# A change to a kernel

A Trainium2 kernel in Tile for eight cores. Each change is traced through the code before it is run; then its result is given, and at the end why.

## The inputs

From the reference program:

~~~python
D_MODEL = 1024
BATCH = 1
SEQ = 512
DEPTH = 2
N_MIXERS = 2
N_META = 16
N_HEADS = 8
HEAD_DIM = D_MODEL // (2 * N_HEADS)
V_DIM = 2 * HEAD_DIM
CONV_WIDTH = 3
CONV_GROUPS = 8
D_FF = 4 * D_MODEL
Q_BLOCK = 128
RMS_EPS = 1e-6
N_ATTN_LAYERS = (DEPTH + 1) // 2
N_CONV_LAYERS = DEPTH // 2
DEPTH_2 = 1
CHUNK = 64
D_MIX = D_MODEL
D_POOL = D_MIX // 2
POOL_WINDOWS = (2, 4, 8, 16)
N_POOL_GROUPS = len(POOL_WINDOWS)
POOL_GROUP = D_POOL // N_POOL_GROUPS
D_RWKV = D_MIX - D_POOL
RWKV_HEAD = 64
N_RWKV_HEADS = D_RWKV // RWKV_HEAD
DECAY_LORA = 64
AAA_LORA = 64
D_SHIFT = 3 * D_RWKV + DECAY_LORA + AAA_LORA
D_IN = 2 * D_POOL + D_SHIFT + D_RWKV
NORM_EPS = 1e-6
GN_EPS = 64e-5
_drawn_inputs = setup_float32
def setup_float32(seed=0):
    out = dict(first_inputs(seed))
    for name, value in second_inputs(seed + 1).items():
        if name != "x":
            out[name + "_2"] = value
    return out
def setup_float32(seed=0):
    import zlib
    import numpy as np
    out = dict(_drawn_inputs(seed))
    spreads = {}
    factors = {'pool_scale_2': 7.931,
     'a0_2': 6.386,
     'k_k_2': 21.71,
     'k_a_2': 3.415,
     'gn_gain_2': 6.109,
     'gn_bias_2': 28.195}
    for name, (base, spread) in spreads.items():
        noise = np.random.default_rng([zlib.crc32(name.encode()), seed]).standard_normal(out[name].shape)
        drawn = base * np.exp(spread * noise) if base else spread * noise
        out[name] = __import__('jax').numpy.asarray(drawn.astype(out[name].dtype))
    for name, factor in factors.items():
        out[name] = (out[name] * factor).astype(out[name].dtype)
    return out
def setup_inputs():
    return {k: jnp.asarray(v).astype(jnp.bfloat16) for k, v in setup_float32(0).items()}
~~~

## The kernel

This version passes the check below. Parts that the changes do not touch are left out, as marked.

~~~python
import math
import concourse.bass as bass
from concourse import mybir
from concourse.masks import make_identity
from concourse.replica_groups import get_cc_xor_peer_info
BF = mybir.dt.bfloat16
F32 = mybir.dt.float32
U8 = mybir.dt.uint8
AF = mybir.ActivationFunctionType
OP = mybir.AluOpType
AXL = mybir.AxisListType
GROUPS = [list(range(8))]
EPS = 1e-6
GN_EPS = 64e-5
CDEC = math.exp(-0.5)
_ALL = ("core_a", "core_b", "hbm")
def input_shard_spec():
    return {
        "w_up": (None, None, _ALL),
        "w_down": (None, _ALL, None),
    }
def kernel(tc, ins, outs):
    nc = tc.nc
    V, S, G, T, SY = nc.vector, nc.scalar, nc.gpsimd, nc.tensor, nc.sync
    pid = nc.partition_id()
    def after(bi, dep):
        tc.add_manual_dep(bi.ins, dep.ins.name, mybir.DependencyInfo(mybir.DependencyClass.Sync, mybir.DependencyReason.DATA), reason="load gate")
    def bc(ap, shape, axis):
        return ap.unsqueeze(axis).to_broadcast(shape)
    S.preload_act_table_set("natural_log_exp_and_others")
    def nosync(bi, dep):
        tc.add_manual_dep(bi.ins, dep.ins.name, mybir.DependencyInfo(mybir.DependencyClass.NoSync, mybir.DependencyReason.DATA), reason="order")
    def rsq(out, in_, eps, scale=1.0, tmp=None, bias2=None):
        tmp = out if tmp is None else tmp
        n = out.shape[0]
        a = S.activation(out=tmp, in_=in_, func=AF.Ln, bias=eps[0:n], scale=scale)
        if bias2 is None:
            b = S.activation(out=out, in_=tmp, func=AF.Exp, scale=-0.5)
        else:
            b = S.activation(out=out, in_=tmp, func=AF.Exp, scale=-0.5, bias=bias2[0:n])
        return a, b
    with tc.sbuf_pool(name="wts", bufs=1) as W, tc.sbuf_pool(name="per", bufs=1) as P, tc.sbuf_pool(name="rot", bufs=2) as R2:
        win_cm = tc.sbuf_pool(name="win", bufs=1)
        WI = win_cm.__enter__()
        w_in1 = WI.tile([128, 8, 3072], BF, name="w_in1")
        warm = P.tile([128, 128], BF, name="warm")
        V.memset(warm[:], 0.0)
        xt = P.tile([128, 4, 1024], BF, name="xt", tag="ev")
# ... lines 49 to 51 left out
        xm = P.tile([16, 1024], BF, name="xm")
        S.dma_start(out=xm[:], in_=ins["meta_tokens"][:, :])
        wq = P.tile([128, 8, 3, 128], BF, name="wq", tag="dcv")
        for j in range(3):
            SY.dma_start(out=wq[:, :, j, :], in_=ins["w_in"][0, :, bass.ds(pid * 128 + j * 1024, 128)].rearrange("(k p) c -> p k c", p=128))
        vrow = P.tile([128, 128], BF, name="vrow")
        G.memset(vrow[:], 0.0)
        vrow2 = P.tile([128, 128], BF, name="vrow2")
        G.memset(vrow2[:], 0.0)
        S.dma_start(out=vrow[0:64, :], in_=ins["norm_g"].rearrange("l j (k p) -> (l j k) p", p=128))
        S.dma_start(out=vrow[104:105, :], in_=ins["subln_g"][:, :])
        lv = P.tile([128, 256], BF, name="lv")
        S.dma_start(out=lv[:], in_=ins["lambda_params"][0].rearrange("a b -> (a b)").partition_broadcast(128))
# ... lines 65 to 79 left out
        epsc = P.tile([128, 4], F32, name="epsc")
# ... lines 81 to 85 left out
        ident = P.tile([128, 128], BF, name="ident")
        make_identity(nc, ident[:])
        onesD = P.tile([128, 128], BF, name="onesD")
        G.memset(onesD[:], 1.0 / 1024)
        ones128 = P.tile([128, 128], BF, name="ones128")
        G.memset(ones128[:], 1.0 / 128)
        slt = P.tile([128, 8], F32, name="slt")
        for h in range(8):
            G.memset(slt[:, h:h + 1], 8.0 * 2.0 ** -(h + 1))
        slope = P.tile([128, 1], F32, name="slope")
        V.tensor_copy(slope[:], slt[:, bass.ds(pid, 1)])
        bt_i = P.tile([128, 528], F32, name="bt_i", tag="part0")
        G.iota(bt_i[:], pattern=[[1, 528]], base=-400, channel_multiplier=-1, allow_small_or_imprecise_dtypes=True)
        bt = P.tile([128, 528], F32, name="bt", tag="part1")
        hold = []
        bti = V.tensor_scalar(out=bt[:], in0=bt_i[:], scalar1=slope[:], scalar2=None, op0=OP.mult)
        B8 = P.tile([128, 528], F32, name="B8", tag="part2")
        G.affine_select(out=B8[:], in_=bt[:], compare_op=OP.is_ge, fill=-1e30, base=400, pattern=[[-1, 528]], channel_multiplier=1)
        B8m = P.tile([2, 16], F32, name="B8m")
        bmi = P.tile([2, 16], F32, name="bmi")
        G.iota(bmi[:], pattern=[[1, 16]], base=-14, channel_multiplier=-1, allow_small_or_imprecise_dtypes=True)
        bmt = P.tile([2, 16], F32, name="bmt")
        bmti = V.tensor_scalar(out=bmt[:], in0=bmi[:], scalar1=slope[0:2], scalar2=None, op0=OP.mult)
        lastm = G.affine_select(out=B8m[:], in_=bmt[:], compare_op=OP.is_ge, fill=-1e30, base=14, pattern=[[-1, 16]], channel_multiplier=1)
        def load_sq(src, name, **kw):
            w = W.tile([128, 8, 1024], BF, name=name, tag="wo", bufs=2)
            return w
        hres = P.tile([128, 8, 66], F32, name="hres")
        halo = nc.dram_tensor("halo_rows", [8, 2, 1024], BF)
        nosync(G.dma_start(out=halo[0], in_=ins["meta_tokens"][14:16, :]), lastm)
        nosync(G.dma_start(out=halo[1:8], in_=ins["x"][0, 0:448, :].rearrange("(j t) d -> j t d", t=64)[:, 62:64, :]), lastm)
        xo = P.tile([66, 1024], BF, name="xo", tag="maT")
        nosync(G.dma_start(out=xo[2:66, :], in_=ins["x"][0, bass.ds(pid * 64, 64), :]), lastm)
        G.dma_start(out=xo[0:2, :], in_=halo[bass.ds(pid, 1)].rearrange("o t d -> (o t) d"))
        w_out0 = W.tile([128, 8, 1024], BF, name="w_out0", tag="wo", bufs=2)
        SY.dma_start(out=w_out0[:], in_=ins["w_out"][0].rearrange("(k p) c -> p k c", p=128))
        wup0 = W.tile([128, 8, 512], BF, name="wup0", tag="wup")
        SY.dma_start(out=wup0[:], in_=ins["w_up"][0].rearrange("(k p) c -> p k c", p=128))
        wdn0 = W.tile([128, 4, 1024], BF, name="wdn0", tag="wdn")
# ... lines 125 to 127 left out
        hT = P.tile([128, 8, 528], BF, name="hT", tag="rec")
        QK = P.tile([128, 2, 528], BF, name="QK", tag="part3")
        Vt = [P.tile([128, 128], BF, name=f"Vt{t}") for t in range(4)]
        Vm = P.tile([16, 128], BF, name="Vm")
        ob = P.tile([128, 8, 66], BF, name="ob")
        oall = P.tile([128, 8, 66], BF, name="oall")
        vec = P.tile([128, 128], F32, name="vec")
        gs = P.tile([128, 1], F32, name="gs")
        psA_cm = tc.psum_pool(name="psA", bufs=1)
        PS = psA_cm.__enter__()
        def pst(shape=(128, 512), dt=F32, tag="A", bufs=3, name=None):
            return PS.tile(list(shape), dt, name=name or "pst", tag=tag, bufs=bufs)
        pwm = pst()
        def ballast(n, dep=None):
            for _ in range(n):
                mm = T.matmul(pwm[:, 0:128], warm[:], warm[:], start=True, stop=True)
                if dep is not None:
                    nosync(mm, dep)
# ... lines 146 to 151 left out
        ss = P.tile([128, 5], F32, name="ss")
        V.memset(ss[:], 1024.0)
        rs = P.tile([128, 5], F32, name="rs")
        dgs = {}
        for lo, hi, work in ((0, 2, ((0, 0), (1, 1))), (2, 5, ((2, 1), (4, 0), (3, 0)))):
            for t, on_v in work:
                x, n = (xm, 16) if t == 4 else (xts[t], 128)
                if on_v:
                    junkv = R2.tile([128, 1024], BF, name="junkv")
                    V.tensor_tensor_reduce(out=junkv[0:n], in0=x[0:n, :], in1=x[0:n, :], scale=1.0, scalar=0.0, op0=OP.mult, op1=OP.add, accum_out=ss[0:n, t:t + 1])
                else:
                    junk = R2.tile([128, 1024], BF, name="junk")
# ... lines 164 to 167 left out
            for t in range(lo, hi):
                dg = P.tile([128, 128], BF, name=f"dg{t}")
# ... lines 170 to 174 left out
        lpr = P.tile([128, 2, 64], F32, name="lpr")
# ... lines 176 to 178 left out
        lsum = P.tile([128, 2], F32, name="lsum")
        V.tensor_reduce(out=lsum[:], in_=lpr[:], axis=AXL.X, op=OP.add)
        lex = P.tile([128, 2], F32, name="lex")
        S.activation(out=lex[:], in_=lsum[:], func=AF.Exp)
        nlam = P.tile([128, 1], F32, name="nlam")
        V.tensor_scalar(out=nlam[:], in0=lex[:, 1:2], scalar1=lex[:, 0:1], scalar2=-0.2, op0=OP.subtract, op1=OP.add)
# ... lines 185 to 210 left out
        def attend(i):
# ... lines 212 to 215 left out
            sums = R2.tile([128, 2], F32, name="sums")
            nmx = R2.tile([128, 2], F32, name="nmx")
            ps, ds = [], []
            for c in range(2):
                sp = pst(tag="S", bufs=2, name="sp")
                qc, kc = QK[64 * c:64 * c + 64, 0, q0:q0 + nq], QK[64 * c:64 * c + 64, 1]
                tn = R2.tile([128, 528], F32, name="tn")
                acc = nmx[0:nq, c:c + 1]
                if i == 3:
                    spm = pst(name="spm")
                    nmm = R2.tile([128, 1], F32, name="nmm")
# ... lines 227 to 237 left out
                p = R2.tile([128, 528], BF, name=f"p{c}")
                S.activation(out=p[0:nq, 0:16 + nk], in_=tn[0:nq, 0:16 + nk], func=AF.Exp, bias=nmx[0:nq, c:c + 1], scale=-1.0, accum_out=sums[0:nq, c:c + 1])
                ps.append(p)
                rr = R2.tile([128, 1], F32, name=f"rr{c}")
                V.reciprocal(rr[0:nq], sums[0:nq, c:c + 1])
                dd = R2.tile([128, 128], BF, name=f"d{c}")
# ... lines 244 to 252 left out
            am = R2.tile([16, 128], BF, name="am")
            V.tensor_copy(am[:, 0:nq], po[0:16, 256:256 + nq])
            nb = nk // 128
            if nb:
                aT = R2.tile([128, 512], BF, name="aT")
# ... lines 258 to 267 left out
            sq = R2.tile([128, 128], BF, name="sqo")
# ... lines 269 to 274 left out
            rsd = R2.tile([128, 128], F32, name="rsd")
# ... lines 276 to 285 left out
        def tile_qkv(t):
            pq = stageA(xts[t], 128, 16 + 128 * t, t)
            V.tensor_copy(Vt[t][:], pq[:, 256:384])
# ... lines 289 to 303 left out
        def exchange(dst, src, **kw):
            with tc.collective(replica_groups=GROUPS, shared_outs=[dst], sems=1) as cc:
                (recv,) = cc.sems
                inc = cc.remote_dma_broadcast_einops(dst, src, remote_sem=recv, **kw)
                cc.wait_inc(recv, inc, acquire=[dst])
# ... lines 309 to 311 left out
        PS = PS_cm.__enter__()
        def ps1(name="b", dt=F32, w=512):
            return PS.tile([128, w], dt, name=name, tag="B", bufs=8)
        M_ = P
        def stat_rstd(sq, n):
            st = ps1("st")
            for k in range(8):
                T.matmul(st[:, 0:n], onesD[:], sq[:, k, 0:n], start=(k == 0), stop=(k == 7))
            rstd = R2.tile([128, 66], F32, name="rstd")
            rsq(rstd[:, 0:n], st[:, 0:n], eps1)
            return rstd
        def spin(ps, n, dep):
            for _ in range(n):
                mm = T.matmul(ps[:, 384:512], warm[:], warm[:], start=True, stop=True)
                nosync(mm, dep)
        def stats(sqs, n):
            st = ps1("st")
            for k in range(8):
                mm = T.matmul(st[:, 0:n], onesD[:], sqs[k // 4][:, k % 4, 0:n], start=(k == 0), stop=(k == 7))
            rstd = R2.tile([128, 66], F32, name="rstd")
            later["rs"] = rsq(rstd[:, 0:n], st[:, 0:n], eps1)[1]
            return rstd, mm
        def norms(mps, gpost, gpre, n, o, out, spins=(0, 0), each=None, add_only=False):
# ... lines 335 to 339 left out
            else:
                sqs, mgs = [], []
                for q in range(2):
                    sq = R2.tile([128, 4, 66], BF, name=f"sq{q}")
                    mg = R2.tile([128, 4, 66], F32, name=f"mg{q}")
# ... lines 345 to 356 left out
            for q in range(2):
                sq = R2.tile([128, 4, 66], BF, name=f"sq{q}")
                S.activation(out=sq[:, :, 0:n], in_=h3[q], func=AF.Square)
                sqs.append(sq)
            for q in range(2):
                hg = R2.tile([128, 4, 66], F32, name=f"hg{q}")
# ... lines 363 to 371 left out
        def gather(name, n):
            hb = [R2.tile([128, 4, n], BF, name=f"{name}h{q}", bufs=1) for q in range(2)]
            ev = P.tile([128, 2, 8, 4, n], BF, name=name, tag="ev")
            cm = tc.collective(replica_groups=GROUPS, shared_outs=[ev[:]], sems=2)
            cc = cm.__enter__()
            def each(q):
                inc = cc.remote_dma_broadcast_einops(ev[:, q], hb[q][:], remote_sem=cc.sems[q], repeat="R p a f -> S p R a f")
                cc.wait_inc(cc.sems[q], inc, acquire=[ev[:, q]])
                if q == 1:
                    cm.__exit__(None, None, None)
            return [h[:] for h in hb], ev, each
        def proj(w, rhs, n, hook=None):
            mps = []
            for q in range(2):
                pm = ps1("pm")
                for kk in range(4):
                    c = 4 * q + kk
                    for k in range(8):
                        mm = T.matmul(pm[:, kk * n:(kk + 1) * n], w[:, k, c * 128:(c + 1) * 128], rhs(k), start=(k == 0), stop=(k == 7))
                        if hook is not None and c == 0 and k == 0:
                            hook(mm)
                mps.append(pm[:, 0:4 * n].rearrange("p (k n) -> p k n", k=4))
            return mps
        def mlp(wup, wdn, ev, n, l, hooks, hook2, mid=None):
            aT = P.tile([128, 4, 2, 4 * n], BF, name=f"aT{l}", tag="maT")
            pus = [ps1("pu") for _ in range(8)]
            for q in range(2):
                for j in range(4):
                    for hf in range(2):
# ... lines 401 to 408 left out
                        if q == 1:
                            ru = R2.tile([128, 4 * n], BF, name="ru")
                            S.activation(out=ru[:], in_=pu[:, 0:4 * n], func=AF.Relu)
                            V.tensor_tensor(out=aT[:, j, hf, :], in0=ru[:], in1=ru[:], op=OP.mult)
            rec = P.tile([128, 4, 8, 2, n], BF, name=f"rec{l}", tag="rec")
            parts = [P.tile([128, 8, 2, n], BF, name=f"part{l}{g}", tag=f"part{g}") for g in range(4)]
            with tc.collective(replica_groups=GROUPS, shared_outs=[rec[:]], sems=4) as cc:
                for g in range(4):
                    for c in range(2):
                        for hf in range(2):
# ... lines 419 to 426 left out
                            else:
                                S.copy(out=dst, in_=src)
                    inc = cc.remote_dma_broadcast_einops(rec[:, g], parts[g][:], remote_sem=cc.sems[g], rearrange="R p S c f -> S p R c f")
                    cc.wait_inc(cc.sems[g], inc, acquire=[rec[:, g]])
            if mid is not None:
                mid()
            mps = []
# ... lines 434 to 443 left out
        w_out1 = W.tile([128, 8, 1024], BF, name="w_out1", tag="wo", bufs=2)
        def load_win(lo, hi, mm):
            for q in range(lo, hi):
                after(SY.dma_start(out=w_in1[:, q, :], in_=ins["w_in"][1, q * 128:(q + 1) * 128, :]), mm)
        wz = W.tile([128, 8, 576], BF, name="wz")
        lw = P.tile([128, 64], BF, name="lw")
        pw = P.tile([128, 64], BF, name="pw")
        later = {}
        def load_wz(lo, hi, mm):
            wi = ins["w_in_2"][0].rearrange("(k p) c -> p k c", p=128)
            for (c0, wd, off) in ((256, 128, 2560), (0, 64, pid * 64 + 1024), (64, 64, pid * 64 + 1536),
                                  (128, 64, pid * 64 + 2048), (192, 64, pid * 64 + 2688),
                                  (384, 128, (pid // 2) * 128), (512, 64, pid * 64 + 512))[lo:hi]:
                src = wi[:, :, off:off + wd] if isinstance(off, int) else wi[:, :, bass.ds(off, wd)]
                after(SY.dma_start(out=wz[:, :, c0:c0 + wd], in_=src), mm)
        def hook_a(mm):
            later["mm"] = mm
            load_win(6, 8, mm)
            late_vectors(mm)
        def hook_b(mm):
            after(SY.dma_start(out=w_out1[:], in_=ins["w_out"][1].rearrange("(k p) c -> p k c", p=128)), mm)
            later["wup"] = W.tile([128, 8, 512], BF, name="wup1", tag="wup")
            later["wdn"] = W.tile([128, 4, 1024], BF, name="wdn1", tag="wdn")
            after(SY.dma_start(out=later["wup"][:], in_=ins["w_up"][1].rearrange("(k p) c -> p k c", p=128)), mm)
            after(SY.dma_start(out=later["wdn"][:], in_=ins["w_down"][1].rearrange("(k p) c -> p k c", p=128)), mm)
        mps = proj(w_out0, lambda k: oall[:, k, :], 66, hook=lambda mm: load_win(3, 6, mm))
        hb, ev, each = gather("ev0", 66)
        norms(mps, 8, 16, 66, 0, hb, (14, 30), each)
        def mid0():
            pv2 = ps1("pv2", dt=BF, w=1024)
            T.transpose(pv2[:, 0:128], vrow2[:], ident[:])
            V.tensor_copy(vec[:, 64:104], pv2[:, 64:104])
            V.tensor_copy(vec[:, 105:128], pv2[:, 105:128])
            later["dcv"] = P.tile([128, 24, 128], BF, name="dcv", tag="dcv")
            for jk in range(24):
                V.tensor_scalar(out=later["dcv"][:, jk, :], in0=ident[:], scalar1=vec[:, 80 + jk:81 + jk], scalar2=None, op0=OP.mult)
        mps = mlp(wup0, wdn0, ev, 66, 0, hook_a, hook_b, mid0)
        hc = P.tile([128, 8, 66], BF, name="hc")
        norms(mps, 24, 32, 66, 0, [hc[:, 0:4, :], hc[:, 4:8, :]], (14, 10))
        outi = later["out"]
        def vgate(bi):
            nosync(bi, outi)
        def gate(bi):
            after(bi, later["mm"])
        def cmask(name, dt=BF):
            t = P.tile([128, 128], dt, name=name)
            return t
        bones = P.tile([128, 128], BF, name="bones")
        gate(G.memset(bones[:], 0.0))
        gate(G.memset(bones[0:64, 0:64], 1.0))
        gate(G.memset(bones[64:128, 64:128], 1.0))
        b64 = P.tile([128, 128], BF, name="b64")
        gate(G.tensor_scalar(out=b64[:], in0=bones[:], scalar1=1.0 / 64, scalar2=None, op0=OP.mult))
        cent = P.tile([128, 128], BF, name="cent")
        G.tensor_tensor(out=cent[:], in0=ident[:], in1=b64[:], op=OP.subtract)
        rkm = P.tile([128, 128], BF, name="rkm")
        gate(G.tensor_scalar(out=rkm[:], in0=bones[:], scalar1=vec[:, 112:113], scalar2=0.5, op0=OP.mult, op1=OP.mult))
        I32 = mybir.dt.int32
        pi = R2.tile([128, 64], I32, name="pi")
        gate(G.iota(pi[:], pattern=[[0, 64]], base=0, channel_multiplier=1))
        vgate(V.tensor_scalar(out=pi[:], in0=pi[:], scalar1=63, scalar2=None, op0=OP.bitwise_and))
        fi = R2.tile([128, 64], I32, name="fi")
        gate(G.iota(fi[:], pattern=[[1, 64]], base=0, channel_multiplier=0))
        xi = R2.tile([128, 64], I32, name="xi")
        vgate(V.tensor_tensor(out=xi[:], in0=pi[:], in1=fi[:], op=OP.bitwise_xor))
        mk = P.tile([128, 5, 64], BF, name="mk")
        for j, op in enumerate((OP.is_gt, OP.is_lt, OP.is_le, OP.is_lt, OP.is_le)):
            vgate(V.tensor_tensor(out=mk[:, j, :], in0=pi[:], in1=fi[:], op=op))
        i64 = P.tile([128, 64], BF, name="i64")
        vgate(V.tensor_tensor(out=i64[:], in0=pi[:], in1=fi[:], op=OP.is_equal))
        lmask = []
        for lb in range(6):
            ybm = R2.tile([128, 64], I32, name="ybm")
            vgate(V.tensor_scalar(out=ybm[:], in0=xi[:], scalar1=lb, scalar2=None, op0=OP.logical_shift_right))
            lm = P.tile([128, 2, 64], U8, name=f"lm{lb}")
            vgate(V.scalar_tensor_tensor(out=lm[:], in0=ybm[:].unsqueeze(1).to_broadcast([128, 2, 64]), scalar=1.0, in1=mk[:, 0:2, :], op0=OP.is_equal, op1=OP.mult))
            lmask.append(lm)
        smask = P.tile([128, 256], F32, name="smask")
        gate(G.memset(smask[:], 1.0))
        gate(G.memset(smask[:].rearrange("p (c t) -> p c t", t=64)[:, :, 0:1], 0.0))
        ptab = P.tile([128, 8, 5], F32, name="ptab")
# ... lines 525 to 529 left out
        pcol = P.tile([128, 5], F32, name="pcol")
        vgate(V.tensor_copy(pcol[:], ptab[:, bass.ds(pid, 1), :].rearrange("p o c -> p (o c)")))
        cnt = P.tile([128, 16], F32, name="cnt")
        gate(G.iota(cnt[:], pattern=[[1, 16]], base=1, channel_multiplier=0, allow_small_or_imprecise_dtypes=True))
        rcnt = P.tile([128, 17], F32, name="rcnt")
        vgate(V.tensor_scalar(out=rcnt[:, 0:16], in0=cnt[:], scalar1=pcol[:, 4:5], scalar2=None, op0=OP.min))
        vgate(V.tensor_copy(rcnt[:, 16:17], pcol[:, 4:5]))
        vgate(V.reciprocal(rcnt[:], rcnt[:]))
        dI = P.tile([128, 144], F32, name="dI")
        gate(G.iota(dI[:], pattern=[[1, 144]], base=0, channel_multiplier=-1, allow_small_or_imprecise_dtypes=True))
        bw = P.tile([128, 144], F32, name="bw")
        vgate(V.tensor_scalar(out=bw[:], in0=dI[:], scalar1=pcol[:, 4:5], scalar2=None, op0=OP.is_lt))
        vgate(V.scalar_tensor_tensor(out=bw[:], in0=dI[:], scalar=0.0, in1=bw[:], op0=OP.is_ge, op1=OP.mult))
        BM = P.tile([128, 144], BF, name="BM")
        vgate(V.tensor_scalar(out=BM[:, 128:144], in0=bw[:, 128:144], scalar1=rcnt[:, 16:17], scalar2=None, op0=OP.mult))
        vgate(V.scalar_tensor_tensor(out=BM[:, 0:128], in0=bw[:, 0:128], scalar=rcnt[:, 16:17], in1=ident[:], op0=OP.mult, op1=OP.subtract))
        B0 = P.tile([128, 128], BF, name="B0")
        vgate(V.tensor_tensor(out=bw[:, 0:16], in0=bw[:, 0:16], in1=rcnt[:, 0:16], op=OP.mult))
        vgate(V.tensor_tensor(out=B0[:, 0:16], in0=bw[:, 0:16], in1=ident[:, 0:16], op=OP.subtract))
        vgate(V.tensor_copy(B0[:, 16:128], BM[:, 16:128]))
        v2 = P.tile([128, 10], F32, name="v2")
        vgate(V.tensor_scalar(out=v2[:, 0:3], in0=vec[:, 105:108], scalar1=-1.0, scalar2=1.0, op0=OP.mult, op1=OP.add))
        vgate(V.tensor_scalar(out=v2[:, 7:10], in0=vec[:, 113:116], scalar1=0.5, scalar2=None, op0=OP.mult))
        vgate(V.tensor_scalar(out=v2[:, 3:5], in0=vec[:, 108:110], scalar1=0.5, scalar2=None, op0=OP.mult))
        vgate(V.tensor_scalar(out=v2[:, 5:6], in0=vec[:, 111:112], scalar1=0.5, scalar2=None, op0=OP.mult))
        vgate(V.tensor_scalar(out=v2[:, 6:7], in0=vec[:, 111:112], scalar1=-0.5, scalar2=1.0, op0=OP.mult, op1=OP.add))
        wup1, wdn1 = later["wup"], later["wdn"]
        w2 = W.tile([128, 8, 1024], BF, name="w2", tag="wo", bufs=2)
        def load_w2(hh, mm):
            after(SY.dma_start(out=w2[64 * hh:64 * hh + 64], in_=ins["w_out_2"][0, 512 * hh:512 * hh + 512, :].rearrange("(r p) c -> p r c", p=64)), mm)
        def hook_d(mm):
            load_wz(0, 7, mm)
            after(SY.dma_start(out=lw[0:64, :], in_=ins["w_up_2"][0, :, bass.ds(pid * 64, 64)]), mm)
            after(SY.dma_start(out=lw[64:128, :], in_=ins["a_up_2"][0, :, bass.ds(pid * 64, 64)]), mm)
            after(SY.dma_start(out=pw[:], in_=ins["pool_w_2"][0, bass.ds(pid // 2, 1), :, bass.ds((pid % 2) * 64, 64)].rearrange("o c d -> (o c) d")), mm)
        by = P.tile([128, 8, 64], BF, name="by")
        for q in range(2):
# ... lines 567 to 574 left out
            cs = R2.tile([128, 4, 66], BF, name="cs")
            S.copy(out=cs[:], in_=pcs[0])
            cu = R2.tile([128, 4, 66], BF, name="cu")
            V.tensor_tensor(out=cu[:], in0=pcs[1], in1=cs[:], op=OP.mult)
            bs = R2.tile([128, 4, 64], BF, name="bs")
            S.copy(out=bs[:], in_=pcs[2][:, :, 2:66])
            py = ps1("py")
            for kk in range(4):
                c = 4 * q + kk
                for j in range(3):
                    T.matmul(py[:, kk * 64:(kk + 1) * 64], later["dcv"][:, j * 8 + c, :], cu[:, kk, j:j + 64], start=(j == 0), stop=(j == 2))
            V.tensor_tensor(out=by[:, 4 * q:4 * q + 4, :], in0=py[:, 0:256].rearrange("p (k n) -> p k n", k=4), in1=bs[:], op=OP.mult)
        win_cm.__exit__(None, None, None)
        late_cm = tc.sbuf_pool(name="late", bufs=1, reuse_waits="tile")
        LT = late_cm.__enter__()
        mps = proj(w_out1, lambda k: by[:, k, :], 64)
        hb, ev, each = gather("ev1", 64)
        norms(mps, 40, 48, 64, 2, hb, (14, 30), each)
        mps = mlp(wup1, wdn1, ev, 64, 1, hook_d, lambda mm: None)
        hb, ev, each = gather("ev2", 64)
        norms(mps, 56, 64, 64, 2, hb, (14, 30), each)
        pre0 = S.preload_act_table_set("exp_and_others")
        nosync(pre0, later["rs"])
        X = P.tile([128, 4, 2, 64], BF, name="X")
        G.tensor_copy(X[:].rearrange("p a b t -> p (a b) t"), i64[:].unsqueeze(1).to_broadcast([128, 8, 64]))
        allo = P.tile([128, 8, 512], BF, name="allo", tag="rec")
        G.memset(allo[:].rearrange("p a b -> p (a b)").bitcast(F32), 0.0)
        def zpart(pz, c0, m, qs):
            for q in qs:
                for k in range(4):
                    later["zmm"] = T.matmul(pz[0:m, :], wz[:, 4 * q + k, c0:c0 + m], ev[:, q, :, k, :], start=(q == 0 and k == 0), stop=(q == 1 and k == 3))
        def shifted(pz, idx):
            zs = R2.tile([128, 513], BF, name="zs")
            G.memset(zs[:, 0:1], 0.0)
            nosync(S.activation(out=zs[:, 1:513], in_=pz[:], func=AF.Copy, scale=vec[:, 105 + idx:106 + idx]), pre0)
            return zs
        def chunked(ap, hh):
            return ap.rearrange("p (s two t) -> p s two t", two=2, t=64)[:, :, hh, :]
        def shift_split(pz, zs, idx, dst, row):
            for hh in range(2):
                V.scalar_tensor_tensor(out=dst[64 * hh:64 * hh + 64].rearrange("p (s t) -> p s t", t=64), in0=chunked(pz[row:row + 64, :], hh), scalar=v2[row:row + 64, idx:idx + 1],
                                       in1=chunked(zs[row:row + 64, 0:512], hh), op0=OP.mult, op1=OP.add)
        def lt(shape, dt, name):
            return LT.tile(shape, dt, name=name)
        rs_, ks_, tgb = [lt([128, 256], F32, n) for n in ("r_s", "k_s", "tgb")]
        vs_ = lt([128, 256], BF, "v_s")
        tanhs = []
        pz3, pz1, pz2, pz5 = [ps1("pz") for _ in range(4)]
        zparts = [(pz3, 256, 128), (pz1, 0, 128), (pz2, 128, 128)]
        for q in range(2):
            for a in zparts:
                zpart(*a, (q,))
        zpart(pz5, 512, 64, (0, 1))
        for hh in range(2):
            load_w2(hh, later["zmm"])
        zs3 = shifted(pz3, 2)
        sh3 = lt([128, 512], BF, "sh3")
        V.scalar_tensor_tensor(out=sh3[:], in0=pz3[:], scalar=v2[:, 2:3], in1=zs3[:, 0:512], op0=OP.mult, op1=OP.add)
        tanhs.append(S.activation(out=sh3[0:64, :], in_=sh3[0:64, :], func=AF.Tanh))
        zs1 = shifted(pz1, 0)
        shift_split(pz1, zs1, 0, ks_, 64)
        plw = ps1("plw")
        pla = ps1("pla")
        for hh in range(2):
            T.matmul(plw[64 * hh:64 * hh + 64, 0:256].rearrange("p (s t) -> p s t", t=64), lw[0:64, :], chunked(sh3[0:64, :], hh), start=True, stop=True)
        for hh in range(2):
            T.matmul(pla[64 * hh:64 * hh + 64, 0:256].rearrange("p (s t) -> p s t", t=64), lw[64:128, :], chunked(sh3[64:128, :], hh), start=True, stop=True)
        thw = lt([128, 256], F32, "thw")
        tanhs.append(S.activation(out=thw[:], in_=plw[:, 0:256], func=AF.Tanh, scale=0.5, bias=v2[:, 3:4]))
        tha = lt([128, 256], F32, "tha")
        tanhs.append(S.activation(out=tha[:], in_=pla[:, 0:256], func=AF.Tanh, scale=0.5, bias=v2[:, 4:5]))
        ksq = lt([128, 256], BF, "ksq")
        S.activation(out=ksq[:], in_=ks_[:], func=AF.Square, scale=vec[:, 110:111])
        pks = ps1("pks")
        T.matmul(pks[:, 0:256], bones[:], ksq[:], start=True, stop=True)
        logw = lt([128, 256], F32, "logw")
        V.tensor_scalar(out=logw[:], in0=thw[:], scalar1=-CDEC / 2, scalar2=-CDEC / 2, op0=OP.mult, op1=OP.add)
        L = lt([128, 256], F32, "Lc")
        V.tensor_tensor_scan(out=L[:], data0=smask[:], data1=logw[:], initial=0.0, op0=OP.mult, op1=OP.add)
        L3 = L[:].rearrange("p (c t) -> p c t", t=64)
        D1 = lt([128, 256], F32, "D1")
        D13 = D1[:].rearrange("p (c t) -> p c t", t=64)
        V.tensor_tensor(out=D13, in0=L3, in1=L3[:, :, 31:32].to_broadcast([128, 4, 64]), op=OP.subtract)
        rn = lt([128, 256], F32, "rn")
        V.tensor_scalar(out=rn[:], in0=pks[:, 0:256], scalar1=1e-24, scalar2=None, op0=OP.max)
        na = lt([128, 256], F32, "na")
        G.tensor_scalar(out=na[:], in0=tha[:], scalar1=-0.5, scalar2=-0.5, op0=OP.mult, op1=OP.add)
        tga = P.tile([64, 512], F32, name="tga", tag="maT")
        for hh in range(2):
            tanhs.append(S.activation(out=tgb[64 * hh:64 * hh + 64].rearrange("p (s t) -> p s t", t=64), in_=chunked(pz2[64:128, :], hh), func=AF.Tanh, scale=0.5))
        tanhs.append(S.activation(out=tga[:], in_=pz5[0:64, :], func=AF.Tanh, scale=0.5))
        pre = S.preload_act_table_set("natural_log_exp_and_others")
        for tt in tanhs:
            nosync(pre, tt)
        la, _ = rsq(rn[:], rn[:], zero1, scale=2.0 ** 20, bias2=ln10)
        nosync(la, pre)
        D3 = lt([128, 256], F32, "D3")
        V.tensor_tensor(out=D3[:], in0=D1[:], in1=logw[:], op=OP.subtract)
        E1, E2, E3 = [lt([128, 256], F32, n) for n in ("E1", "E2", "E3")]
        S.activation(out=E2[:], in_=D1[:], func=AF.Exp, scale=-1.0)
        S.activation(out=E3[:], in_=D3[:], func=AF.Exp)
        nae = lt([128, 256], F32, "nae")
        G.tensor_tensor(out=nae[:], in0=na[:], in1=E2[:], op=OP.mult)
        S.activation(out=E1[:], in_=D1[:], func=AF.Exp)
        AR = lt([128, 2, 256], BF, "AR")
        kk = lt([128, 256], F32, "kk")
        V.scalar_tensor_tensor(out=kk[:], in0=ks_[:], scalar=vec[:, 110:111], in1=rn[:], op0=OP.mult, op1=OP.mult)
        V.tensor_tensor(out=AR[:, 0, :], in0=kk[:], in1=E3[:], op=OP.mult)
        bn = lt([128, 256], BF, "bn")
        V.tensor_tensor(out=bn[:], in0=kk[:], in1=nae[:], op=OP.mult)
        def ch(c):
            return slice(64 * (c % 2), 64 * (c % 2) + 64), c // 2, slice(64 * (c // 2), 64 * (c // 2) + 64)
        CM = lt([128, 4, 5, 64], BF, "CM")
        TOK = lt([128, 4, 5, 64], BF, "TOK")
        WU = lt([128, 4, 2, 64], BF, "WU")
        for sl in range(4):
            pn = ps1("pn")
            for hh in range(2):
                rows, _, cols = ch(2 * sl + hh)
                T.matmul(pn[rows, 0:64], AR[rows, 0, cols], bn[rows, cols], start=True, stop=True)
                T.matmul(pn[rows, 64:128], bn[rows, cols], AR[rows, 0, cols], start=True, stop=True)
            V.tensor_tensor(out=CM[:, sl, 0:2], in0=pn[:, 0:128].rearrange("p (a t) -> p a t", a=2), in1=mk[:, 0:2], op=OP.mult)
            V.copy_predicated(X[:, sl], lmask[0][:], CM[:, sl, 0:2, :])
        pgs = [ps1("pinv") for _ in range(4)]
        shift_split(pz1, zs1, 0, rs_, 0)
        V.tensor_tensor(out=AR[:, 1, :], in0=rs_[:], in1=E1[:], op=OP.mult)
        kt = lt([128, 256], F32, "kt")
        V.tensor_scalar(out=kt[:], in0=tha[:], scalar1=v2[:, 5:6], scalar2=v2[:, 6:7], op0=OP.mult, op1=OP.add)
        k2 = lt([128, 256], F32, "k2")
        V.tensor_tensor(out=k2[:], in0=kt[:], in1=ks_[:], op=OP.mult)
        kap = lt([128, 256], BF, "kap")
        V.tensor_tensor(out=kap[:], in0=k2[:], in1=E2[:], op=OP.mult)
        zs2 = shifted(pz2, 1)
        shift_split(pz2, zs2, 1, vs_, 0)
        sg = lt([128, 256], F32, "sg")
        for hh in range(2):
            V.scalar_tensor_tensor(out=sg[64 * hh:64 * hh + 64].rearrange("p (s t) -> p s t", t=64), in0=tgb[64 * hh:64 * hh + 64].rearrange("p (s t) -> p s t", t=64), scalar=1.0,
                                   in1=chunked(pz2[64:128, :], hh), op0=OP.add, op1=OP.mult)
        V.scalar_tensor_tensor(out=tga[:], in0=tga[:], scalar=1.0, in1=pz5[0:64, :], op0=OP.add, op1=OP.mult)
        def level(li):
            last = li == 5
# ... lines 716 to 718 left out
            for sl in range(4):
                m12 = pgs[sl][:, off:off + 128].rearrange("p (d t) -> p d t", d=2)
                rrs.append(pgs[sl][:, off + 128:off + 256].rearrange("p (d t) -> p d t", d=2))
                for hh in range(2):
                    rows = slice(64 * hh, 64 * hh + 64)
                    if not last:
                        T.matmul(m12[rows, 0, :], CM[rows, sl, 1, :], X[rows, sl, 0, :], start=True, stop=True)
                    T.matmul(m12[rows, 1, :], CM[rows, sl, 0, :], X[rows, sl, 1, :], start=True, stop=True)
                ms = R2.tile([128, 2, 64], BF, name=f"ms{sl}")
                S.copy(out=ms[:, lo:2, :], in_=m12[:, lo:2, :])
                mss.append(ms)
            for sl in range(4):
                rr = rrs[sl]
                for hh in range(2):
                    rows = slice(64 * hh, 64 * hh + 64)
                    if not last:
                        T.matmul(rr[rows, 0, :], X[rows, sl, 1, :], mss[sl][rows, 0, :], start=True, stop=True)
                    T.matmul(rr[rows, 1, :], X[rows, sl, 0, :], mss[sl][rows, 1, :], start=True, stop=True)
                V.copy_predicated(X[:, sl, lo:2, :], lmask[li][:, lo:2, :], rr[:, lo:2, :])
        level(1)
        level(2)
        ptk = ps1("ptk", dt=BF, w=1024)
        ptv = ptk[:].rearrange("p (s j t) -> p s j t", s=4, j=4)
        for c in range(8):
            rows, sl, cols = ch(c)
            T.transpose(ptv[rows, sl, 2, :], kap[rows, cols], ident[rows, rows])
            T.transpose(ptv[rows, sl, 3, :], vs_[rows, cols], ident[rows, rows])
        S.copy(out=TOK[:, :, 3:5, :], in_=ptv[:, :, 2:4, :])
        for g in range(2):
            pq = ps1("pq")
            for sl in (2 * g, 2 * g + 1):
                for hh in range(2):
                    rows, _, cols = ch(2 * sl + hh)
                    o = 192 * (sl - 2 * g)
                    T.matmul(pq[rows, o:o + 64], bn[rows, cols], AR[rows, 1, cols], start=True, stop=True)
                    T.matmul(pq[rows, o + 64:o + 192].rearrange("p (a t) -> p a t", a=2), kap[rows, cols], AR[rows, :, cols], start=True, stop=True)
            V.tensor_tensor(out=CM[:, 2 * g:2 * g + 2, 2:5], in0=pq[:, 0:384].rearrange("p (s a t) -> p s a t", s=2, a=3),
                            in1=mk[:, 2:5].unsqueeze(1).to_broadcast([128, 2, 3, 64]), op=OP.mult)
        level(3)
        ptk2 = ps1("ptk2", dt=BF, w=1024)
        ptv2 = ptk2[:, 0:512].rearrange("p (s j t) -> p s j t", s=4, j=2)
        for c in range(8):
            rows, sl, cols = ch(c)
            T.transpose(ptv2[rows, sl, 0, :], AR[rows, 0, cols], ident[rows, rows])
            T.transpose(ptv2[rows, sl, 1, :], bn[rows, cols], ident[rows, rows])
        S.copy(out=TOK[:, :, 0, :], in_=ptv2[:, :, 0, :])
        S.copy(out=TOK[:, :, 2, :], in_=ptv2[:, :, 1, :])
        pm = ps1("pmv")
        for c in range(8):
            rows, sl, cols = ch(c)
            T.matmul(pm[rows, cols], CM[rows, sl, 3, :], TOK[rows, sl, 4, :], start=True, stop=True)
        S.copy(out=TOK[:, :, 1, :], in_=pm[:, 0:256].rearrange("p (s t) -> p s t", t=64))
        level(4)
        level(5)
# ... lines 773 to 775 left out
        G.tensor_copy(lcx[0:64, 1:4], D13[64:128, 0:3, 63])
        G.tensor_tensor(out=lcx[:], in0=lcx[:], in1=L3[:, :, 31], op=OP.add)
        esc = lt([128, 4], F32, "esc")
        S.activation(out=esc[:], in_=lcx[:], func=AF.Exp)
        RQ = lt([128, 4, 64], BF, "RQ")
        GT = lt([128, 4, 64], BF, "GT")
        HS = lt([128, 4, 64], F32, "HS")
        Z = lt([128, 4, 64], BF, "Z")
# ... lines 784 to 786 left out
        for g in range(2):
            for c in range(4 * g, 4 * g + 4):
                rows, sl, _ = ch(c)
                T.matmul(pwv[rows, sl, :], X[rows, sl, 1, :], TOK[rows, sl, 0:2, :].rearrange("p a t -> p (a t)"), start=True, stop=True)
            (S.copy if g == 0 else V.tensor_copy)(out=WU[:, 2 * g:2 * g + 2].rearrange("p s a t -> p s (a t)"), in_=pwv[:, 2 * g:2 * g + 2, :])
        pg = ps1("pg")
        ph = ps1("ph")
        prq = ps1("prq")
        yps = ps1("yps")
        for c in range(8):
            rows, sl, cols = ch(c)
            if c < 7:
                orow, _, ocol = ch(c + 1)
                T.matmul(ph[orow, ocol], TOK[rows, sl, 3, :], TOK[rows, sl, 4, :], start=True, stop=False)
                T.matmul(ph[orow, ocol], TOK[rows, sl, 2, :], WU[rows, sl, 1, :], start=False, stop=True)
            T.matmul(pg[rows, cols], WU[rows, sl, 0, :], TOK[rows, sl, 2, :], start=True, stop=True)
        phv = ph[:, 0:256].rearrange("p (s t) -> p s t", t=64)
        V.tensor_tensor(out=HS[64:128], in0=phv[64:128], in1=esc[64:128].unsqueeze(2).to_broadcast([64, 4, 64]), op=OP.mult)
        V.tensor_copy(Z[64:128, 0, :], HS[64:128, 0, :])
        V.tensor_tensor(out=GT[:], in0=pg[:, 0:256].rearrange("p (s t) -> p s t", t=64), in1=i64[:].unsqueeze(1).to_broadcast([128, 4, 64]), op=OP.add)
        V.tensor_tensor(out=HS[0:64, 1:4], in0=phv[0:64, 1:4], in1=esc[0:64, 1:4].unsqueeze(2).to_broadcast([64, 3, 64]), op=OP.mult)
        pzcs = []
        yzp = ps1("yzp")
        def outputs():
            for c in range(8):
                rows, sl, cols = ch(c)
                T.matmul(prq[rows, cols], WU[rows, sl, 0, :], CM[rows, sl, 2, :], start=True, stop=True)
            for c in range(8):
                rows, sl, cols = ch(c)
                T.matmul(yps[rows, cols], TOK[rows, sl, 4, :], CM[rows, sl, 4, :], start=True, stop=False)
                T.matmul(yps[rows, cols], WU[rows, sl, 1, :], CM[rows, sl, 2, :], start=False, stop=True)
            V.tensor_tensor(out=RQ[:].rearrange("p s t -> p (s t)"), in0=prq[:, 0:256], in1=AR[:, 1, :], op=OP.add)
        for c in range(1, 7):
            rows, sl, cols = ch(c)
            orow, osl, _ = ch(c + 1)
            pz_ = ps1("pzc")
            T.matmul(pz_[orow, 0:64], GT[rows, sl, :], Z[rows, sl, :], start=True, stop=True)
            V.scalar_tensor_tensor(out=Z[orow, osl, :], in0=pz_[orow, 0:64], scalar=esc[orow, osl:osl + 1], in1=HS[orow, osl, :], op0=OP.mult, op1=OP.add)
            if c == 1:
                outputs()
        for c in range(8):
            rows, sl, cols = ch(c)
            T.matmul(yzp[rows, cols], Z[rows, sl, :], RQ[rows, sl, :], start=True, stop=True)
        pzu = ps1("pzu")
        for r in range(8):
            for k in range(8):
                T.matmul(pzu[64 * (r % 2):64 * (r % 2) + 64, 128 * (r // 2):128 * (r // 2) + 128], ev[:, k // 4, r, k % 4, :], wz[:, k, 384:512], start=(k == 0), stop=(k == 7))
        utok = lt([128, 4, 128], BF, "utok")
        S.copy(out=utok[:].rearrange("p a b -> p (a b)"), in_=pzu[:])
        ppl = ps1("ppl")
        for t in range(4):
            T.matmul(ppl[:, 128 * t:128 * t + 128], utok[:, t, :], (BM if t else B0)[:, 0:128], start=True, stop=(t == 0))
            if t:
                T.matmul(ppl[:, 128 * t:128 * t + 16], utok[:, t - 1, :], BM[:, 128:144], start=False, stop=True)
        plb = lt([128, 512], BF, "plb")
        S.copy(out=plb[:], in_=ppl[:])
        pmix = ps1("pmix")
        T.matmul(pmix[0:64, :], pw[:], plb[:], start=True, stop=True)
        ysrc = lt([128, 8, 64], BF, "ysrc")
        V.scalar_tensor_tensor(out=ysrc[0:64].rearrange("p a b -> p (a b)"), in0=pmix[0:64, :], scalar=v2[0:64, 9:10], in1=tga[:], op0=OP.mult, op1=OP.mult)
        rk = lt([128, 256], BF, "rk")
        G.tensor_tensor(out=rk[:], in0=rs_[:], in1=k2[:], op=OP.mult)
        pbo = ps1("pbo")
        T.matmul(pbo[:, 0:256], rkm[:], rk[:], start=True, stop=True)
        p1 = lt([128, 256], F32, "p1")
        V.tensor_tensor(out=p1[:], in0=pbo[:, 0:256], in1=vs_[:], op=OP.mult)
        V.scalar_tensor_tensor(out=p1[:], in0=p1[:], scalar=v2[:, 8:9], in1=sg[:], op0=OP.add, op1=OP.mult)
        sgg = lt([128, 256], F32, "sgg")
        V.tensor_scalar(out=sgg[:], in0=sg[:], scalar1=v2[:, 7:8], scalar2=None, op0=OP.mult)
        yi = lt([128, 256], F32, "yi")
        S.copy(out=yi[:], in_=yps[:, 0:256])
        yb = lt([128, 256], BF, "yb")
        V.tensor_tensor(out=yb[:], in0=yzp[:, 0:256], in1=yi[:], op=OP.add)
        pyc = ps1("pyc")
        T.matmul(pyc[:, 0:256], cent[:], yb[:], start=True, stop=True)
        ysq = lt([128, 256], BF, "ysq")
        S.activation(out=ysq[:], in_=pyc[:, 0:256], func=AF.Square)
        yg = lt([128, 256], F32, "yg")
        V.tensor_tensor(out=yg[:], in0=pyc[:, 0:256], in1=sgg[:], op=OP.mult)
# ... lines 866 to 871 left out
        V.tensor_tensor(out=yg[:], in0=yg[:], in1=rv[:], op=OP.mult)
        for hh in range(2):
            V.tensor_tensor(out=ysrc[64:128].rearrange("p (s two) t -> p s two t", two=2)[:, :, hh, :], in0=yg[64 * hh:64 * hh + 64].rearrange("p (s t) -> p s t", t=64),
                            in1=p1[64 * hh:64 * hh + 64].rearrange("p (s t) -> p s t", t=64), op=OP.add)
        yall = LT.tile([128, 8, 64], BF, name="yall")
        exchange(yall[:], ysrc[:], rearrange="R p S f -> S p R f")
        mps = proj(w2, lambda k: yall[:, k, :], 64)
        xf = LT.tile([128, 8, 64], BF, name="xf")
# ... lines 880 to 883 left out
        fo = LT.tile([128, 512], BF, name="fo")
        V.tensor_copy(fo[:, 0:256], pf[:, 0:256])
        S.copy(out=fo[:, 256:512], in_=pf[:, 256:512])
        with tc.collective(replica_groups=GROUPS, shared_outs=[allo[:]], sems=1) as cc:
            for arm in tc.SwitchCoreId([mybir.EngineType.Pool]):
# ... lines 889 to 894 left out
        for hh in range(2):
# ... lines 896 to 900 left out
~~~

## The check

Each version is built for the chip and then run in the instruction-level simulator with its race detector on. The run must end, and the outputs must be finite and agree with the reference within bounds. A version can fail by a data race, a semaphore race, a deadlock, NaN or inf, wrong values, a read of memory that it has not written, or a refusal by the build. The simulator fills memory that was never written with NaN and refuses most reads of bytes that still belong to an earlier tile. Tile gives a tile its slot at its first write; tiles of one tag take their slots in the order in which the code first writes them, while other ready work may be reordered; a deadlock over slots is found when the kernel is built. The race detector takes semaphore waits and drains, with what follows from them, as order. Queue order serves between TensorE's matmuls and transposes, except in the row-tile case below; on another engine it does not order a compute instruction's write after an earlier compute instruction's read, whatever the distance. It also counts as data races, when nothing orders them, two engines on one PSUM bank and 32-partition quadrant, reads included; two matmuls from different row tiles of one tiling mode into one bank and quadrant; and two Pool instructions in which different Q7 cores both read or both write the same 16 partitions, the cores being counted from each operand's start partition. A wait on an engine's compute instruction covers its earlier compute instructions. Most reads of SBUF or PSUM bytes last written under another tensor's name are refused, padding included.

## Change 1, to the kernel above

~~~diff
--- before.py
+++ after.py
@@ -599,10 +599,14 @@
         G.tensor_copy(X[:].rearrange("p a b t -> p (a b) t"), i64[:].unsqueeze(1).to_broadcast([128, 8, 64]))
         allo = P.tile([128, 8, 512], BF, name="allo", tag="rec")
         G.memset(allo[:].rearrange("p a b -> p (a b)").bitcast(F32), 0.0)
+        def inorder(mm):
+            if later.get("zmm") is not None:
+                nosync(mm, later["zmm"])
+            later["zmm"] = mm
         def zpart(pz, c0, m, qs):
             for q in qs:
                 for k in range(4):
-                    later["zmm"] = T.matmul(pz[0:m, :], wz[:, 4 * q + k, c0:c0 + m], ev[:, q, :, k, :], start=(q == 0 and k == 0), stop=(q == 1 and k == 3))
+                    inorder(T.matmul(pz[0:m, :], wz[:, 4 * q + k, c0:c0 + m], ev[:, q, :, k, :], start=(q == 0 and k == 0), stop=(q == 1 and k == 3)))
         def shifted(pz, idx):
             zs = R2.tile([128, 513], BF, name="zs")
             G.memset(zs[:, 0:1], 0.0)
@@ -620,11 +624,10 @@
         vs_ = lt([128, 256], BF, "v_s")
         tanhs = []
         pz3, pz1, pz2, pz5 = [ps1("pz") for _ in range(4)]
-        zparts = [(pz3, 256, 128), (pz1, 0, 128), (pz2, 128, 128)]
         for q in range(2):
-            for a in zparts:
-                zpart(*a, (q,))
-        zpart(pz5, 512, 64, (0, 1))
+            zpart(pz3, 256, 128, (q,))
+            zpart(pz1, 0, 128, (q,))
+        zpart(pz2, 128, 128, (0,))
         for hh in range(2):
             load_w2(hh, later["zmm"])
         zs3 = shifted(pz3, 2)
@@ -634,11 +637,12 @@
         zs1 = shifted(pz1, 0)
         shift_split(pz1, zs1, 0, ks_, 64)
         plw = ps1("plw")
-        pla = ps1("pla")
+        pla = plw[:, 256:512]
         for hh in range(2):
-            T.matmul(plw[64 * hh:64 * hh + 64, 0:256].rearrange("p (s t) -> p s t", t=64), lw[0:64, :], chunked(sh3[0:64, :], hh), start=True, stop=True)
+            inorder(T.matmul(plw[64 * hh:64 * hh + 64, 0:256].rearrange("p (s t) -> p s t", t=64), lw[0:64, :], chunked(sh3[0:64, :], hh), start=True, stop=True))
         for hh in range(2):
-            T.matmul(pla[64 * hh:64 * hh + 64, 0:256].rearrange("p (s t) -> p s t", t=64), lw[64:128, :], chunked(sh3[64:128, :], hh), start=True, stop=True)
+            inorder(T.matmul(pla[64 * hh:64 * hh + 64, 0:256].rearrange("p (s t) -> p s t", t=64), lw[64:128, :], chunked(sh3[64:128, :], hh), start=True, stop=True))
+        zpart(pz2, 128, 128, (1,))
         thw = lt([128, 256], F32, "thw")
         tanhs.append(S.activation(out=thw[:], in_=plw[:, 0:256], func=AF.Tanh, scale=0.5, bias=v2[:, 3:4]))
         tha = lt([128, 256], F32, "tha")
@@ -646,7 +650,12 @@
         ksq = lt([128, 256], BF, "ksq")
         S.activation(out=ksq[:], in_=ks_[:], func=AF.Square, scale=vec[:, 110:111])
         pks = ps1("pks")
-        T.matmul(pks[:, 0:256], bones[:], ksq[:], start=True, stop=True)
+        inorder(T.matmul(pks[:, 0:256], bones[:], ksq[:], start=True, stop=True))
+        zpart(pz5, 512, 64, (0, 1))
+        pzu = ps1("pzu")
+        for r in range(8):
+            for k in range(8):
+                T.matmul(pzu[64 * (r % 2):64 * (r % 2) + 64, 128 * (r // 2):128 * (r // 2) + 128], ev[:, k // 4, r, k % 4, :], wz[:, k, 384:512], start=(k == 0), stop=(k == 7))
         logw = lt([128, 256], F32, "logw")
         V.tensor_scalar(out=logw[:], in0=thw[:], scalar1=-CDEC / 2, scalar2=-CDEC / 2, op0=OP.mult, op1=OP.add)
         L = lt([128, 256], F32, "Lc")
@@ -687,23 +696,28 @@
         CM = lt([128, 4, 5, 64], BF, "CM")
         TOK = lt([128, 4, 5, 64], BF, "TOK")
         WU = lt([128, 4, 2, 64], BF, "WU")
-        for sl in range(4):
+        for g in range(2):
             pn = ps1("pn")
-            for hh in range(2):
-                rows, _, cols = ch(2 * sl + hh)
-                T.matmul(pn[rows, 0:64], AR[rows, 0, cols], bn[rows, cols], start=True, stop=True)
-                T.matmul(pn[rows, 64:128], bn[rows, cols], AR[rows, 0, cols], start=True, stop=True)
-            V.tensor_tensor(out=CM[:, sl, 0:2], in0=pn[:, 0:128].rearrange("p (a t) -> p a t", a=2), in1=mk[:, 0:2], op=OP.mult)
-            V.copy_predicated(X[:, sl], lmask[0][:], CM[:, sl, 0:2, :])
+            for sl in (2 * g, 2 * g + 1):
+                o = 128 * (sl - 2 * g)
+                for hh in range(2):
+                    rows, _, cols = ch(2 * sl + hh)
+                    T.matmul(pn[rows, o:o + 64], AR[rows, 0, cols], bn[rows, cols], start=True, stop=True)
+                    T.matmul(pn[rows, o + 64:o + 128], bn[rows, cols], AR[rows, 0, cols], start=True, stop=True)
+            V.tensor_tensor(out=CM[:, 2 * g:2 * g + 2, 0:2], in0=pn[:, 0:256].rearrange("p (s a t) -> p s a t", s=2, a=2), in1=mk[:, 0:2].unsqueeze(1).to_broadcast([128, 2, 2, 64]), op=OP.mult)
+            for sl in (2 * g, 2 * g + 1):
+                V.copy_predicated(X[:, sl], lmask[0][:], CM[:, sl, 0:2, :])
+        utok = lt([128, 4, 128], BF, "utok")
+        S.copy(out=utok[:].rearrange("p a b -> p (a b)"), in_=pzu[:])
         pgs = [ps1("pinv") for _ in range(4)]
         shift_split(pz1, zs1, 0, rs_, 0)
         V.tensor_tensor(out=AR[:, 1, :], in0=rs_[:], in1=E1[:], op=OP.mult)
         kt = lt([128, 256], F32, "kt")
-        V.tensor_scalar(out=kt[:], in0=tha[:], scalar1=v2[:, 5:6], scalar2=v2[:, 6:7], op0=OP.mult, op1=OP.add)
+        G.tensor_scalar(out=kt[:], in0=tha[:], scalar1=v2[:, 5:6], scalar2=v2[:, 6:7], op0=OP.mult, op1=OP.add)
         k2 = lt([128, 256], F32, "k2")
-        V.tensor_tensor(out=k2[:], in0=kt[:], in1=ks_[:], op=OP.mult)
+        G.tensor_tensor(out=k2[:], in0=kt[:], in1=ks_[:], op=OP.mult)
         kap = lt([128, 256], BF, "kap")
-        V.tensor_tensor(out=kap[:], in0=k2[:], in1=E2[:], op=OP.mult)
+        G.tensor_tensor(out=kap[:], in0=k2[:], in1=E2[:], op=OP.mult)
         zs2 = shifted(pz2, 1)
         shift_split(pz2, zs2, 1, vs_, 0)
         sg = lt([128, 256], F32, "sg")
@@ -793,18 +807,22 @@
         ph = ps1("ph")
         prq = ps1("prq")
         yps = ps1("yps")
-        for c in range(8):
-            rows, sl, cols = ch(c)
-            if c < 7:
-                orow, _, ocol = ch(c + 1)
-                T.matmul(ph[orow, ocol], TOK[rows, sl, 3, :], TOK[rows, sl, 4, :], start=True, stop=False)
-                T.matmul(ph[orow, ocol], TOK[rows, sl, 2, :], WU[rows, sl, 1, :], start=False, stop=True)
-            T.matmul(pg[rows, cols], WU[rows, sl, 0, :], TOK[rows, sl, 2, :], start=True, stop=True)
         phv = ph[:, 0:256].rearrange("p (s t) -> p s t", t=64)
-        V.tensor_tensor(out=HS[64:128], in0=phv[64:128], in1=esc[64:128].unsqueeze(2).to_broadcast([64, 4, 64]), op=OP.mult)
-        V.tensor_copy(Z[64:128, 0, :], HS[64:128, 0, :])
-        V.tensor_tensor(out=GT[:], in0=pg[:, 0:256].rearrange("p (s t) -> p s t", t=64), in1=i64[:].unsqueeze(1).to_broadcast([128, 4, 64]), op=OP.add)
-        V.tensor_tensor(out=HS[0:64, 1:4], in0=phv[0:64, 1:4], in1=esc[0:64, 1:4].unsqueeze(2).to_broadcast([64, 3, 64]), op=OP.mult)
+        pgv = pg[:, 0:256].rearrange("p (s t) -> p s t", t=64)
+        for g in range(2):
+            for c in range(4 * g, 4 * g + 4):
+                rows, sl, cols = ch(c)
+                if c < 7:
+                    orow, _, ocol = ch(c + 1)
+                    T.matmul(ph[orow, ocol], TOK[rows, sl, 3, :], TOK[rows, sl, 4, :], start=True, stop=False)
+                    T.matmul(ph[orow, ocol], TOK[rows, sl, 2, :], WU[rows, sl, 1, :], start=False, stop=True)
+                T.matmul(pg[rows, cols], WU[rows, sl, 0, :], TOK[rows, sl, 2, :], start=True, stop=True)
+        def hs(p0, s0, s1):
+            V.tensor_tensor(out=HS[p0:p0 + 64, s0:s1], in0=phv[p0:p0 + 64, s0:s1], in1=esc[p0:p0 + 64, s0:s1].unsqueeze(2).to_broadcast([64, s1 - s0, 64]), op=OP.mult)
+        V.tensor_tensor(out=Z[64:128, 0, :], in0=phv[64:128, 0], in1=esc[64:128, 0:1].to_broadcast([64, 64]), op=OP.mult)
+        V.tensor_tensor(out=GT[:], in0=pgv, in1=i64[:].unsqueeze(1).to_broadcast([128, 4, 64]), op=OP.add)
+        hs(0, 1, 4)
+        hs(64, 1, 4)
         pzcs = []
         yzp = ps1("yzp")
         def outputs():
@@ -827,12 +845,6 @@
         for c in range(8):
             rows, sl, cols = ch(c)
             T.matmul(yzp[rows, cols], Z[rows, sl, :], RQ[rows, sl, :], start=True, stop=True)
-        pzu = ps1("pzu")
-        for r in range(8):
-            for k in range(8):
-                T.matmul(pzu[64 * (r % 2):64 * (r % 2) + 64, 128 * (r // 2):128 * (r // 2) + 128], ev[:, k // 4, r, k % 4, :], wz[:, k, 384:512], start=(k == 0), stop=(k == 7))
-        utok = lt([128, 4, 128], BF, "utok")
-        S.copy(out=utok[:].rearrange("p a b -> p (a b)"), in_=pzu[:])
         ppl = ps1("ppl")
         for t in range(4):
             T.matmul(ppl[:, 128 * t:128 * t + 128], utok[:, t, :], (BM if t else B0)[:, 0:128], start=True, stop=(t == 0))
~~~

### Trace

1. Hunks in the order of the diff.
 - `inorder` is added: a NoSync edge from `later["zmm"]` to each new matmul. `zpart` now uses it.
 - The projection order becomes pz3 and pz1 for q 0 and 1, then pz2 for q=0 only. `load_w2` is gated on that last matmul.
 - `pla` becomes `plw[:, 256:512]`, one PSUM bank in place of two. Its four matmuls go through `inorder`, and pz2 q=1 follows.
 - `pks` is put in order, pz5 moves after it, and pzu moves up.
 - `pn` goes from four tiles to two with offset `o`. The CM multiply covers two slices at once. `utok` moves up.
 - `kt`, `k2`, `kap` move from `V` to `G`.
 - The `ph`/`pg` loop is regrouped, `hs` replaces two HS writes, and Z chunk 1 is written straight from PSUM.
 - The old pzu and utok block is removed.

2. `inorder` chain. Can a NoSync edge close a cycle? `later` has no `"zmm"` at first, so `later.get` returns None and the first matmul gets no edge. The chain then runs pz3 q0 (4 matmuls), pz1 q0 (4), pz3 q1, pz1 q1, pz2 q0, plw hh0, plw hh1, pla hh0, pla hh1, pz2 q1, pks, pz5. The plw matmuls need sh3, which needs pz3; pks needs ksq, which needs ks_, which needs pz1. Each of those inputs comes from earlier in the chain, so there is no cycle.

3. `load_w2` gate. The last zmm is now the matmul of pz2 with q=0, k=3. w2 is the third tile of tag "wo" with two slots, so it takes the slot of w_out0, whose only printed reader is `proj(w_out0, ...)` far earlier. An earlier gate only lets the load start sooner.

4. Tag "B", 8 slots. First writes run pz3, pz1, pz2, plw, pks, pz5, pzu, pn(g=0): eight tiles. pn(g=1) needs a free slot, and pz3 is finished after `zs3` and `sh3`, neither of which depends on pn. The four pgs tiles then need slots: plw ends at thw and tha, pks at rn, pzu at utok, and the pn tiles at CM. pz1, pz2 and pz5 end at rs_, vs_/sg and tga, all written before `level(1)`. Nothing that frees those slots waits on pgs. The slot count holds.

5. pz2 is left open between q=0 and q=1. Can another matmul clear its bits? Those in between write plw's bank. A `start=True` clears only its own bank, so pz2's partial sum stands.

6. `pla` inside plw. Allocation and shape: 512 fp32 fill one 2 KiB bank; thw reads columns 0:256 and tha reads 256:512. Slicing an AP again is as legal as `pcs[2][:, :, 2:66]`. The start flag of pla hh0 clears bits over columns 0:512 on partitions 0-63, but plw hh0 is a complete single-matmul group and nothing adds to it later, so the values are unharmed.

7. The same four matmuls, by array tile. Each contracts 64 rows and gives 64 outputs.
 - plw hh0: `lw[0:64, :]` and sh3[0:64]; row tile 0, output partitions 0-63.
 - plw hh1: row tile 0, output partitions 64-127.
 - pla hh0: `lw[64:128, :]` and sh3[64:128]; row tile 64, output partitions 0-63.
 - pla hh1: row tile 64, output partitions 64-127.
 
 Before the change the row-64 pair had its own bank. Now plw hh0 and pla hh0 write one bank and quadrants 0 and 1 from two row tiles; plw hh1 and pla hh1 do the same in quadrants 2 and 3. The Trainium skill's page "PSUM — Partial Sum Buffer" says that different row tiles may not access one bank at the same time and that software must synchronise them; disjoint columns do not help, since the unit is bank and quadrant.

8. Does anything order these pairs? `inorder` adds only a NoSync edge, which is queue order. Queue order between TensorE instructions serves except for two matmuls from different row tiles of one tiling mode into one bank and quadrant, and Tile adds no more for these pairs within one tile. A wait would do if it covered plw and preceded pla. pla hh0's inputs are lw and sh3[64:128], written by `V.scalar_tensor_tensor` from pz3 and zs3. plw additionally waits on the Tanh of sh3[0:64]. None of these producers depends on the plw matmuls. The first reader of plw, thw, is traced after pla and feeds neither pla matmul. The pairs stay unordered on every schedule.

9. Do other matmuls share the fault? In pn, row tile and output partitions are both `rows`: slices sl=0 and sl=1 share a bank, but row tile 0 always writes 0-63 and row tile 64 always writes 64-127. ph uses `rows` into `orow`: even c is 0 into 64, odd c is 64 into 0, again one row tile per quadrant. pzu contracts all 128 rows. None of these repeats the fault.

10. CM multiply. `pn[:, 0:256]` as (s 2, a 2, t 64) matches mk[:, 0:2] broadcast to [128, 2, 2, 64]. For sl=3, g=1, o=128, so columns 128:256 land in CM[:, 3, 0:2]. copy_predicated then reads CM as before.

11. `G` operands. kt reads tha and v2, k2 reads ks_, kap reads E2: all SBUF, so the rule that GpSimd cannot reach PSUM is kept. Each core reads only its own partitions of kt and k2, and the outputs are fresh tiles.

12. HS and Z. hs(0,1,4) and hs(64,1,4) leave slot 0 unwritten. Readers take HS[orow, osl] for c+1 from 2 to 7, so osl is 1 to 3. Chunk 1 is Z[64:128, 0, :], written directly from phv and esc. Z for chunk 0 is not in the printed lines and is untouched. The readers close this one.

13. utok and pzu. wz columns 384:512 are loaded by `load_wz(0, 7, mm)`, and ev is the ev2 tile that pz3 already reads. ppl still reads utok after its new, earlier write. `utok` keeps its shape and pool.

14. Weighing. The one fault found is in steps 7 and 8: pairs of matmuls from row tiles 0 and 64 into plw's bank with only queue order between them. It is certain on every schedule and met before the later hunks run. The forecast is a refusal by the race detector over a PSUM bank conflict between plw and pla.

Verdict before the run: it fails with a data race (chance of passing: 6 in 100).

### Result

The version failed with a data race.

~~~text
concourse.bass_interp.WorkerRaceCondition: Worker process crashed during simulation: 1 (exit code 1), 2 (exit code 1), 3 (exit code 1), 4 (exit code 1), 5 (exit code 1), 6 (exit code 1), 7 (exit code 1), 8 (exit code 1)
Worker 1 raised bass_rust.PsumBankConflict: PSUM bank conflict (core 0): PE WRITE(plw_2289) and the earlier PE WRITE(plw_2289) both use PSUM bank 0, partitions 0-31, and nothing orders them: the earlier instruction is PE instruction #2502 and engine PE is only synchronized with PE instructions through #2484. PSUM collision: two Tensor Engine matmuls from different row tiles (stationary operands at SBUF partitions 0 and 64, tiling mode 64x64) write the same PSUM bank quadrant (partitions 0-63 and 0-63) without ordering. The PE array runs different row tiles of one tiling mode concurrently; on t [cut]
Prior Instruction I-2290 :  PE Matmult wait:S[Activation_88]>=132 out=[dt.float32@plw_2289_set:[[512, 64], [1, 256]]] in=[dt.bfloat16@sh3_2281_set:[[512, 64], [128, 4], [1, 64]], dt.bfloat16@lw_827_set:[[64, 64], [1, 64]]] start_tensor_calc=True stop_tensor_calc=True tile_size=(64, 64) tile_position=(0, 0) ldweights=False  layer=timed_kernel
Current Instruction I-2292 :  PE Matmult out=[dt.float32@plw_2289_set+256:[[512, 64], [1, 256]]] in=[dt.bfloat16@sh3_2281_set+32768:[[512, 64], [128, 4], [1, 64]], dt.bfloat16@lw_827_set+4096:[[64, 64], [1, 64]]] start_tensor_calc=True stop_tensor_calc=True tile_size=(64, 64) tile_position=(64, 0) ldweights=False  layer=timed_kernel
Prior Instruction Traceback:
File "kernel.py", line 642, in kernel
inorder(T.matmul(plw[64 * hh:64 * hh + 64, 0:256].rearrange("p (s t) -> p s t", t=64), lw[0:64, :], chunked(sh3[0:64, :], hh), start=True, stop=True))
~~~

## Trying a fix

Steps 7 and 8 found this fault: prior I-2290 is plw hh0 at tile_position (0, 0), current I-2292 is pla hh0 at (64, 0), both in bank 0. PE instruction #2502 is unordered, synchronization reaching only #2484. Giving `pla` its own bank again separates both pairs.

~~~diff
--- before.py
+++ after.py
@@ -638,5 +638,5 @@
         shift_split(pz1, zs1, 0, ks_, 64)
         plw = ps1("plw")
-        pla = plw[:, 256:512]
+        pla = ps1("pla")
         for hh in range(2):
             inorder(T.matmul(plw[64 * hh:64 * hh + 64, 0:256].rearrange("p (s t) -> p s t", t=64), lw[0:64, :], chunked(sh3[0:64, :], hh), start=True, stop=True))
~~~

Row tile 64 no longer writes plw's bank, for either `hh`. Nine tag "B" tiles now precede pn(g=1): pz3, pz1, pz2, plw, pla, pks, pz5, pzu and pn(g=0). The last takes pz3's slot; thw and tha then free two more without needing pn, so slots suffice. The matmul chain stays acyclic. What remains is a second fault the first one hid, perhaps in the Pool work beside the partition-shifting `lcx` copies. Chance of passing: 77 in 100.

The patched version passed the check.

The run confirms the patch: giving `pla` its own bank cures the fault without added order. It gives up only the shared bank, the rest of the change staying. The slots suffice in this build; that pn(g=0) takes pz3's own slot was not shown. The forecast's plural "`lcx` copies" guesses at left-out lines, since one copy from shifted partitions is printed; no fault showed there. The patched version was not run on a chip.

## Why change 1 failed

The deciding rule is in the message and in the Trainium skill's page "PSUM — Partial Sum Buffer": two matmuls from different row tiles of one tiling mode may not write one bank and quadrant together. Before the change, `pla = ps1("pla")` protected these lines, since two live tiles never share a bank. A chip would be harmed too: that page records error 1004 for such pairs at four or more fp32 columns per matmul, and these write 256 each.

The trace in hindsight. The forecast was right, and steps 7 and 8 decided it.

Step 4's count is tested by a harder case. The failing version has eight first writes up to the first pn; the patched version adds pla as a ninth, and its pass settles the slots for that version, while the failing one needs one fewer. The pass also settles, in the simulator, the doubts closed in steps 5, 9, 11 and 12, whose lines it keeps. Step 12 left Z for chunk 0 to lines not printed and rested nothing on it.

To carry over. When two groups of matmuls are merged into one PSUM bank, list for each the start partition of its stationary operand and its output partitions; if different row tiles of one tiling mode meet in one bank and quadrant with no wait between them, disjoint columns and a NoSync edge do not make it safe.
